# A change to a kernel

A Trainium2 kernel in Tile for eight cores. Each change is traced through the code before it is run; then its result is given, and at the end why.

## The inputs

From the reference program:

~~~python
D_MODEL = 1024
BATCH = 1
SEQ = 512
DEPTH = 2
GRID_W = 64
CTX_LEN = 256
HEAD_DIM = 64
GQA_Q_HEADS = 8
GQA_KV_HEADS = 2
GQA_GROUP = GQA_Q_HEADS // GQA_KV_HEADS
DIFF_HEADS = 4
DIFF_V_DIM = 2 * HEAD_DIM
CONV_CH = 512
CONV_WIDTH = 31
D_FF = -(-8 * D_MODEL // (3 * 256)) * 256
Q_BLOCK = 128
ROPE_THETA = 10000.0
EPS = 1e-6
ATTN_SCALE = HEAD_DIM ** -0.5
GQA_Q_W = GQA_Q_HEADS * HEAD_DIM
GQA_KV_W = GQA_KV_HEADS * HEAD_DIM
DIFF_QK_W = DIFF_HEADS * 2 * HEAD_DIM
DIFF_V_W = DIFF_HEADS * DIFF_V_DIM
CONV_IN_W = 2 * CONV_CH
IN_WIDTHS = (GQA_Q_W, GQA_KV_W, GQA_KV_W, DIFF_QK_W, DIFF_QK_W, DIFF_V_W, CONV_IN_W)
D_IN = sum(IN_WIDTHS)
IN_OFFSETS = tuple(int(v) for v in np.cumsum(IN_WIDTHS)[:-1])
N_BRANCH = 3
kernel_name = "hybrid_gqa_diffattn_conformer_prefix_dit"
~~~

The reference program's inputs, by name, type and shape, before any split over the cores:

~~~text
x: bfloat16 [1, 512, 1024]
c: bfloat16 [1, 1024]
ctx: bfloat16 [1, 256, 1024]
c_ctx: bfloat16 [1024]
w_mod: bfloat16 [2, 1024, 6144]
b_mod: bfloat16 [2, 6144]
g_norm1: bfloat16 [2, 1024]
w_in: bfloat16 [2, 1024, 3328]
w_gate: bfloat16 [2, 1024, 3072]
b_gate: bfloat16 [2, 3072]
g_q_gqa: bfloat16 [2, 64]
g_k_gqa: bfloat16 [2, 64]
g_q_diff: bfloat16 [2, 64]
g_k_diff: bfloat16 [2, 64]
lambda_q1: bfloat16 [2, 64]
lambda_k1: bfloat16 [2, 64]
lambda_q2: bfloat16 [2, 64]
lambda_k2: bfloat16 [2, 64]
g_subln: bfloat16 [2, 128]
w_dw: bfloat16 [2, 31, 512]
b_dw: bfloat16 [2, 512]
g_conv_ln: bfloat16 [2, 512]
b_conv_ln: bfloat16 [2, 512]
w_a: bfloat16 [2, 512, 1024]
w_b: bfloat16 [2, 512, 1024]
w_c: bfloat16 [2, 512, 1024]
w_out: bfloat16 [2, 1024, 1024]
g_norm2: bfloat16 [2, 1024]
w_ffn_in: bfloat16 [2, 1024, 5632]
w_ffn_out: bfloat16 [2, 2816, 1024]
~~~

## The kernel

This version passes the check below. Parts that the changes do not touch are left out, as marked.

~~~python
import math
import ml_dtypes
import numpy as np
from concourse import bass, mybir
AF = mybir.ActivationFunctionType
ALU = mybir.AluOpType
AX = mybir.AxisListType
BF = mybir.dt.bfloat16
F32 = mybir.dt.float32
I32 = mybir.dt.int32
FR = mybir.dt.float32r
G8 = [list(range(8))]
W8 = ("core_a", "core_b", "hbm")
EPS = 1e-6
D = 1024
NT = 768
CT = 256
FF = 2816
FS = 352
def input_shard_spec():
    return {
        "x": (None, None, W8),
# ... lines 23 to 35 left out
def _rope_table():
    t = np.arange(512)
    row, col = (t // 64).astype(np.float32), (t % 64).astype(np.float32)
    inv = (10000.0 ** (-np.arange(16, dtype=np.float32) / 16)).astype(np.float32)
    ang = np.stack([row[:, None] * inv, col[:, None] * inv], axis=1)
    c, s = np.cos(ang), np.sin(ang)
    cc = np.stack([c, c], axis=2).reshape(512, 64)
    ss = np.stack([-s, s], axis=2).reshape(512, 64)
    return np.concatenate([cc, ss], axis=1).astype(np.float32)
def kernel(tc, ins, outs):
    Kernel(tc, ins, outs).run()
class Kernel:
    def __init__(self, tc, ins, outs):
        self.tc, self.nc, self.ins, self.out = tc, tc.nc, ins, outs[0]
        self.cm = None
        self.recent = []
    def open_block(self, name, sems, bufs, skip=0):
        if self.cm is not None:
            self.cm.__exit__(None, None, None)
        self.r = {k: pool.tile(shape, dt, name=f"r_{name}_{k}", **kw) for k, (pool, shape, dt, kw) in bufs.items()}
        self.cm = self.tc.collective(
            replica_groups=G8, shared_outs=[t[:] for t in self.r.values()], sems=sems + skip, stream=name
        )
        self.cc = self.cm.__enter__()
        self.free = list(self.cc.sems)[skip:]
    def close_block(self):
        self.cm.__exit__(None, None, None)
        self.cm = None
    def send(self, *transfers):
        sem = self.free.pop(0)
        tot = 0
        for dst, src, pat, sizes in transfers:
            tot += self.cc.remote_dma_broadcast_einops(dst, src, remote_sem=sem, repeat=pat, sizes=sizes)
        self.cc.wait_inc(sem, tot, acquire=[t[0] for t in transfers])
    def load(self, out, in_, pace=None):
        nc = self.nc
        if pace is not None:
            if len(self.recent) >= pace:
                nc.sync.keepalive_nop([nc.sync.lower_ap(self.recent[-pace])])
            self.recent.append(out)
        nc.sync.dma_start(out=out, in_=in_)
    def fence(self, ap):
        self.nc.sync.keepalive_nop([self.nc.sync.lower_ap(ap)])
    def psA(self):
        return self.pA.tile([128, 2, 512], F32, name="psA", tag="A")
    def psS(self):
        return self.pS.tile([128, 512], F32, name="psS", tag="S")
    def psT(self):
        return self.pS.tile([128, 1024], BF, name="psT", tag="S")
    def warm(self, n):
        ps = self.psS()
        for _ in range(n):
            self.nc.tensor.matmul(ps[:], lhsT=self.idb[:], rhs=self.wsrc[:], start=True, stop=True)
    def rsqrt(self, v, n, eps):
        y = self.sb.tile([128, n], F32, name="rs_y", tag=f"rs_y{n}", bufs=3)
        x = self.sb.tile([128, n], F32, name="rs_x", tag=f"rs_x{n}", bufs=3)
        self.nc.gpsimd.tensor_scalar(out=x[:], in0=v, scalar1=eps, scalar2=None, op0=ALU.add)
        self.nc.gpsimd.tensor_tensor(out=y[:], in0=x[:], in1=self.mhalf[:, 0:n], op=ALU.pow)
        return y
    def run(self):
        tc = self.tc
# ... lines 97 to 101 left out
        ):
            with tc.sbuf_pool(name="p0", bufs=1) as self.ph:
                self.setup()
                self.open_b0()
                for c in range(3):
                    self.norm_a(0, c, f"sr{c}")
                list(self.mods(0, [0, 1]))
                self.weights0()
                self.stagger(self.norm_b(0, 0, c, f"sr{c}", f"hT{c}") for c in range(3))
                self.warm(10)
                self.setup2()
                self.project(0)
            with tc.sbuf_pool(name="p1", bufs=1, reuse_waits="tile") as self.ph:
                self.recent = []
                self.weights2(0)
                self.tab1 = self.tables(1)
                next(self.tab1)
                self.weights3(0)
                self.wmod(0, [2, 3, 4, 5])
                self.weights1()
                self.wmod(1, [0, 1, 2])
                self.attention(0)
                self.ffn_phase(0)
                self.project(1)
                self.attention(1)
                self.ffn_phase(1)
    def open_b0(self):
        sb = self.sb
        b = {f"sr{c}": (sb, [128, 8, 2], F32, {"tag": f"sr{c}"}) for c in range(3)}
        b.update({f"hT{c}": (self.ph, [128, 8, CT], FR, {}) for c in range(3)})
        self.open_block("b0", 6, b, skip=40)
    def open_attn(self, l):
        sb = self.sb
        lat = l == 1
        chunks = (1, 2) if lat else (0, 1, 2)
        b = {}
        if not lat:
            b["csr0"] = (sb, [128, 8, 4], F32, {"tag": "csr0"})
        b["csr1"] = (sb, [128, 8, 8], F32, {"tag": "csr1"})
        for c in chunks:
            b[f"og{c}"] = (sb, [128, 4, CT], BF, {"tag": f"og{c}"})
            b[f"od{c}"] = (sb, [128, 8, 128], BF, {"tag": f"od{c}"})
            b[f"oc{c}"] = (sb, [128, 4, CT], BF, {"tag": f"oc{c}"})
        self.open_block(f"at{l}", (len(chunks) * 3 + (1 if lat else 2)), b)
    def open_ffn(self, l):
        sb, ph = self.sb, self.ph
        chunks = (1, 2) if l else (0, 1, 2)
        b = {}
        for c in chunks:
            b[f"m{c}"] = (ph, [128, 8, CT], BF, {"tag": f"hT{c}_0"})
            b[f"sr{c}"] = (sb, [128, 8, 2], F32, {"tag": f"sr{c}"})
            b[f"h{c}"] = (ph, [128, 8, CT], BF, {"tag": f"hT{c}_1"})
        for c in chunks[:2]:
            b[f"f{c}"] = (ph, [128, 8, 2, CT], BF, {"tag": "hr", "bufs": 2})
            b[f"fb{c}"] = (ph, [128, 6, CT], BF, {"tag": "hrb", "bufs": 2})
        n = len(chunks) * 3 + 2
        if l:
            b["x1"] = (ph, [128, 8, 2, 128], BF, {"tag": "hT0_0"})
# ... lines 160 to 162 left out
    def open_next(self):
        sb, ph = self.sb, self.ph
        b = {"f2": (ph, [128, 8, 2, CT], BF, {"tag": "hr", "bufs": 2}), "fb2": (ph, [128, 6, CT], BF, {"tag": "hrb", "bufs": 2})}
        for c in range(3):
            b[f"sr{c}"] = (sb, [128, 8, 2], F32, {"tag": f"sr{c}"})
            b[f"hT{c}"] = (ph, [128, 8, CT], BF, {"tag": f"hT{c}_0"})
        self.open_block("nx", 7, b)
    def setup(self):
        nc, sb, ins = self.nc, self.sb, self.ins
        pid = self.spid = nc.sync.partition_id()
        self.par = nc.tensor.partition_id() % 2
        self.apar = nc.scalar.partition_id() % 2
        load = self.load
# ... lines 176 to 178 left out
        W = self.W = [{}, {}]
        self.idb = sb.tile([128, 128], BF, name="idb")
        load(self.idb[:], idb_d[:, :])
        xin = self.ph.tile([128, 6, 128], BF, name="xin")
        load(xin[:, 0:2, :], ins["ctx"][0].rearrange("(b p) f -> p b f", p=128))
        load(xin[:, 2:6, :], ins["x"][0].rearrange("(b p) f -> p b f", p=128))
        cin = self.ph.tile([16, 128], BF, name="cin")
        load(cin[0:8, :], ins["c"][0].rearrange("(k p) -> k p", p=128))
        load(cin[8:16, :], ins["c_ctx"].rearrange("(k p) -> k p", p=128))
        vrow = self.ph.tile([16, 128], BF, name="vrow")
        load(vrow[0:12, :], ins["b_mod"].rearrange("l (q n) -> (l q) n", q=6)[:, bass.ds(pid * 128, 128)])
        load(vrow[12:14, :], ins["g_norm1"][:, :])
        load(vrow[14:16, :], ins["g_norm2"][:, :])
        self.idf = sb.tile([128, 128], F32, name="idf")
        load(self.idf[:], idf_d[:, :])
        self.wmod(0, [0, 1])
        self.onesb = sb.tile([128, 1], BF, name="onesb")
        nc.vector.memset(self.onesb[:], 1.0)
        onesf = self.ph.tile([128, 192], F32, name="onesf0")
        nc.gpsimd.memset(onesf[:], 0.0)
        nc.gpsimd.memset(onesf[:, 64:192], 1.0)
        self.onesr = sb.tile([128, 128], FR, name="onesr")
        nc.vector.tensor_copy(self.onesr[:], onesf[:, 64:192])
        self.half = sb.tile([128, 2, 128], FR, name="half")
# ... lines 203 to 206 left out
        self.mhalf = sb.tile([128, 10], F32, name="mhalf")
        nc.gpsimd.memset(self.mhalf[:], -0.5)
        self.wsrc = sb.tile([128, 512], BF, name="wsrc")
        nc.vector.memset(self.wsrc[:], 0.0)
        self.mask2 = sb.tile([128, 2], F32, name="mask2")
# ... lines 212 to 214 left out
        csil = self.ph.tile([16, 2, 128], BF, name="csil")
        cth = self.ph.tile([16, 128], F32, name="cth")
        nc.scalar.activation(out=cth[:], in_=cin[:], func=AF.Tanh, scale=0.5)
        nc.vector.scalar_tensor_tensor(out=cth[:], in0=cth[:], scalar=1.0, in1=cin[:], op0=ALU.add, op1=ALU.mult)
        nc.vector.tensor_scalar_mul(out=cth[:], in0=cth[:], scalar1=0.5)
        nc.vector.tensor_copy(csil[:, 0], cth[:])
        nc.vector.tensor_tensor(out=csil[:, 1], in0=cth[:], in1=csil[:, 0], op=ALU.subtract)
        self.cT = sb.tile([128, 8, 4], BF, name="cT")
# ... lines 223 to 231 left out
        self.vec = sb.tile([128, 90], F32, name="vec")
        nc.vector.tensor_copy(self.vec[:, 0:16], pv[:, 0:16])
        self.xf = sb.tile([128, NT], F32, name="xf")
# ... lines 235 to 239 left out
        self.mod = [sb.tile([128, 6, 2], F32, name=f"mod{l}") for l in range(2)]
        self.aa = [sb.tile([128, 2, 2], F32, name=f"aa{l}") for l in range(2)]
        self.gtm = [sb.tile([128, 2, 2], F32, name=f"gtm{l}") for l in range(2)]
    def setup2(self):
        nc, sb, ins = self.nc, self.sb, self.ins
        pid = self.spid
        load = self.load
        tab = self.tables(0)
        next(tab)
        vrow2 = self.ph.tile([6, 128], BF, name="vrow2")
        load(vrow2[0:6, :], ins["b_gate"].rearrange("l (q n) -> (l q) n", q=3)[:, bass.ds(pid * 128, 128)])
        vrow3 = self.ph.tile([68, 2, 64], BF, name="vrow3")
# ... lines 252 to 255 left out
        gsub = self.ph.tile([128, 2, 128], BF, name="gsub")
        load(gsub[:], ins["g_subln"][:, :].partition_broadcast(128))
        lamt = self.ph.tile([128, 4, 2, 64], BF, name="lamt")
# ... lines 259 to 262 left out
        self.tab0 = tab
        self.idr = sb.tile([128, 128], FR, name="idr")
        nc.vector.tensor_copy(self.idr[:], self.idf[:])
        self.k0 = sb.tile([64, NT], FR, name="k0")
        self.q0 = sb.tile([64, NT], FR, name="q0")
        self.kd = sb.tile([128, NT], FR, name="kd")
        self.qd = sb.tile([128, 384], FR, name="qd")
        self.vg = sb.tile([128, 6, 64], BF, name="vg")
        self.vd = sb.tile([128, 6, 128], BF, name="vd")
        self.ul = sb.tile([128, 512 + 30], BF, name="ul")
        self.uc = sb.tile([128, 256 + 30], BF, name="uc")
# ... lines 274 to 277 left out
    def _setup3(self, vrow2, vrow3, gsub, lamt):
        nc, sb = self.nc, self.sb
# ... lines 280 to 284 left out
        wh = sb.tile([128, 62], F32, name="wh")
        nc.vector.tensor_scalar_mul(out=wh[:], in0=self.vec[:, 28:90], scalar1=0.5)
        id2 = sb.tile([128, 64], F32, name="id2")
        nc.vector.tensor_tensor(out=id2[:], in0=self.idf[:, 0:64], in1=self.idf[:, 64:128], op=ALU.add)
        self.wh, self.id2 = wh, id2
        self.hb = sb.tile([128, 6], F32, name="hb")
        nc.vector.tensor_scalar_mul(out=self.hb[:], in0=self.vec[:, 16:22], scalar1=0.5)
        self.lnh = sb.tile([128, 4], F32, name="lnh")
# ... lines 293 to 295 left out
        for l in range(2):
            lam_init = 0.8 - 0.6 * math.exp(-0.3 * l)
            gsl = sb.tile([128, 128], F32, name=f"gsl{l}")
            nc.vector.tensor_scalar_mul(out=gsl[:], in0=gsub[:, l, :], scalar1=1.0 - lam_init)
            self.gsubs.append(gsl)
            lp = self.ph.tile([128, 2, 64], F32, name=f"lp{l}")
            ld = self.ph.tile([128, 2], F32, name=f"ld{l}")
# ... lines 303 to 306 left out
            nl = sb.tile([128, 1], F32, name=f"nl{l}")
# ... lines 308 to 311 left out
        self.wd = [self.build_wd(0)]
    def wmod(self, l, qs):
        W = self.W[l].setdefault("mod", {})
        src = self.ins["w_mod"][l].rearrange("(k p) (q n) -> q p k n", p=128, q=6)
        for q in qs:
            W[q] = self.ph.tile([128, 8, 128], BF, name=f"wmod{l}_{q}", tag="wst", bufs=4 if l == 0 and q < 2 else 3)
            self.load(W[q][:], src[q][:, :, bass.ds(self.spid * 128, 128)], pace=3)
# ... lines 319 to 332 left out
    def gate_cols(self, l):
        wg = self.ins["w_gate"][l].rearrange("(k p) (q n) -> q p k n", p=128, q=3)
        return [wg[q][:, :, bass.ds(self.spid * 128, 128)] for q in range(3)]
    def weights0(self):
        nc, w, ph = self.nc, self.W[0], self.ph
        w["qkv"] = ph.tile([128, 8, 448], FR, name="wqkv0")
        w["dq"] = ph.tile([128, 8, 128], FR, name="wdq0")
        w["cv"] = ph.tile([128, 8, 128], FR, name="wcv0")
        w["g"] = ph.tile([128, 3, 8, 128], FR, name="wg0")
        c = self.win_cols(0)
        def stage(dst, *srcs):
            st = ph.tile([128, 8, 128], BF, name="wst", tag="wst", bufs=4)
            o = 0
            for s in srcs:
                n = s.shape[-1]
                self.load(st[:, :, o : o + n], s, pace=3)
                o += n
            return lambda: nc.scalar.copy(dst, st[:, :, 0:o])
# ... lines 351 to 359 left out
    def weights1(self):
        w, ph = self.W[1], self.ph
        w["qkv"] = ph.tile([128, 8, 448], BF, name="wqkv1")
        w["dq"] = ph.tile([128, 8, 128], BF, name="wdq1")
        w["cv"] = ph.tile([128, 8, 128], BF, name="wcv1")
        w["g"] = ph.tile([128, 3, 8, 128], BF, name="wg1")
# ... lines 366 to 376 left out
    def weights2(self, l):
        w, ins = self.W[l], self.ins
        for nm in ("w_a", "w_b", "w_c"):
            t = w[nm] = self.ph.tile([128, 4, 128], BF, name=f"{nm}{l}", tag=nm)
            if nm == "w_b":
                self.load(t[:], ins[nm][l].rearrange("(h p) n -> p h n", p=128), pace=3)
            else:
                src = ins[nm][l].rearrange("(R a b) n -> a R b n", R=8, a=4)
                for a in range(4):
                    self.load(t[:, a, :], src[a], pace=3)
        w["out"] = self.ph.tile([128, 8, 128], BF, name=f"wout{l}", tag="wout")
        self.load(w["out"][:], ins["w_out"][l].rearrange("(k p) n -> p k n", p=128), pace=3)
    def weights3(self, l):
        w, ins = self.W[l], self.ins
        fin = ins["w_ffn_in"][l].rearrange("(k p) n -> p k n", p=128)
        w["fi"] = self.ph.tile([128, 8, 2, FS], BF, name=f"wfi{l}", tag="wfi")
        self.load(w["fi"][:, :, 0, :], fin[:, :, bass.ds(self.spid * FS, FS)], pace=3)
        self.load(w["fi"][:, :, 1, :], fin[:, :, bass.ds(self.spid * FS + FF, FS)], pace=3)
        w["fo"] = self.ph.tile([128, 8, 2, 128], BF, name=f"wfo{l}", tag="wfo")
        w["fo2"] = self.ph.tile([128, 6, 128], BF, name=f"wfo2{l}", tag="wfo2")
        srci = ins["w_ffn_out"][l].rearrange("(R i) n -> i R n", R=8)
        for k in range(2):
            self.load(w["fo"][:, :, k, :], srci[k * 128 : (k + 1) * 128], pace=3)
        srcr = ins["w_ffn_out"][l].rearrange("(R i) n -> R i n", R=8)
        for a in range(6):
            self.load(w["fo2"][:, a, :], srcr[:, 256 + a * 16 : 272 + a * 16, :], pace=3)
    def tables(self, l):
        nc, sb, ph = self.nc, self.sb, self.ph
        rr = ph.tile([128, 6, 128], F32, name="rr", tag="mm", bufs=2)
        gg = ph.tile([128, 2, 4, 64], F32, name="gg", tag="mm", bufs=2)
        gb = ph.tile([128, 4, 64], BF, name="gb", tag="gb")
# ... lines 408 to 411 left out
        src = self.rope_d.rearrange("(c r p) n -> p c r n", r=2, p=128)
# ... lines 413 to 422 left out
        CG = sb.tile([128, 2, 10, 64], F32, name=f"CG{l}", tag="CG")
        SG = sb.tile([128, 2, 10, 64], F32, name=f"SG{l}", tag="SG")
        GC = sb.tile([128, 10, 64], F32, name=f"GC{l}", tag="GC")
# ... lines 426 to 447 left out
    def build_wd(self, l):
        wd = self.sb.tile([128, 31, 64], BF, name=f"wd{l}", tag="wd")
        self.nc.vector.tensor_tensor(
            out=wd[:],
            in0=self.id2[:].unsqueeze(1).to_broadcast([128, 31, 64]),
            in1=self.wh[:, l * 31 : (l + 1) * 31].unsqueeze(2).to_broadcast([128, 31, 64]),
            op=ALU.mult,
        )
        return wd
    def mods(self, l, qs):
        nc = self.nc
        q0, n = qs[0], len(qs)
        pm = self.psS()
        for i, q in enumerate(qs):
            for k in range(8):
                nc.tensor.matmul(
                    pm[:, 4 * i : 4 * i + 4], lhsT=self.W[l]["mod"][q][:, k, :], rhs=self.cT[:, k, :], start=(k == 0), stop=(k == 7)
                )
        yield
        m = self.mod[l]
        mv = m[:, q0 : q0 + n, :]
        pv = pm[:, 0 : 4 * n].rearrange("p (q v s) -> p q v s", v=2, s=2)
        nc.vector.tensor_tensor(
            out=mv, in0=pv[:, :, 0, :], in1=self.vec[:, l * 6 + q0 : l * 6 + q0 + n].unsqueeze(2).to_broadcast([128, n, 2]), op=ALU.add
        )
        nc.vector.tensor_tensor(out=mv, in0=pv[:, :, 1, :], in1=mv, op=ALU.add)
        if 1 in qs:
            self.scale_col(l, 0)
        if 4 in qs:
            self.scale_col(l, 1)
        if 5 in qs:
            for i, q in ((0, 2), (1, 5)):
                nc.vector.tensor_scalar_mul(out=self.gtm[l][:, i, :], in0=m[:, q, :], scalar1=0.5)
        yield
    def scale_col(self, l, i):
        nc = self.nc
        nc.vector.tensor_scalar(
            out=self.aa[l][:, i, :],
            in0=self.mod[l][:, 1 + 3 * i, :],
            scalar1=1.0,
            scalar2=self.vec[:, 12 + 2 * i + l : 13 + 2 * i + l],
            op0=ALU.add,
            op1=ALU.mult,
        )
    def norm_a(self, i, c, key):
        nc, sb = self.nc, self.sb
        xs = self.xf[:, c * CT : (c + 1) * CT]
        sq = sb.tile([128, CT], BF, name="sq", tag="sq", bufs=2)
        nc.scalar.activation(out=sq[:], in_=xs, func=AF.Square, scale=1.0 / 32)
        ps = self.psS()
        for b in range(2):
            nc.tensor.matmul(ps[:, b : b + 1], lhsT=sq[:, b * 128 : (b + 1) * 128], rhs=self.onesb[:], start=True, stop=True)
        st = sb.tile([128, 2], F32, name="st", tag="st", bufs=3)
        nc.vector.tensor_copy(st[:], ps[:, 0:2])
        self.send((self.r[key][:], st[:], "R p f -> S p R f", None))
    def norm_b(self, l, i, c, key, dst):
        nc, sb = self.nc, self.sb
        s = 1 if c == 0 else 0
        xs = self.xf[:, c * CT : (c + 1) * CT]
        ss = sb.tile([128, 2], F32, name="ss", tag="ss", bufs=3)
        nc.vector.tensor_reduce(out=ss[:], in_=self.r[key][:].rearrange("p r b -> p b r"), axis=AX.X, op=ALU.add)
        rs = self.rsqrt(ss[:], 2, EPS)
        yield
        dg = sb.tile([128, 2, 128], FR, name="dg", tag="dg", bufs=2)
        for b in range(2):
            nc.vector.tensor_scalar(out=dg[:, b], in0=self.idf[:], scalar1=rs[:, b : b + 1], scalar2=None, op0=ALU.mult)
        pb = self.psS()
        nc.tensor.matmul(pb[:, 0:CT], lhsT=self.onesr[:], rhs=dg[:].rearrange("p b t -> p (b t)"), start=True, stop=True)
        yield
        hf = sb.tile([128, CT], F32, name="hf", tag="hf")
        nc.vector.scalar_tensor_tensor(
            out=hf[:], in0=xs, scalar=self.aa[l][:, i, s : s + 1], in1=pb[:, 0:CT], op0=ALU.mult, op1=ALU.mult
        )
        wide = l == 0 and i == 0
        ho = sb.tile([128, CT], FR if wide else BF, name="ho", tag="ho", bufs=2)
        nc.vector.tensor_scalar(out=ho[:], in0=hf[:], scalar1=self.mod[l][:, 3 * i, s : s + 1], scalar2=None, op0=ALU.add)
        self.send((self.r[dst][:], ho[:], "R p f -> S p R f", None))
        yield
    def stagger(self, gens):
        gens = list(gens)
        n = len(gens)
        for t in range(n + 2):
            for i in range(n - 1, -1, -1):
                if 0 <= t - i < 3:
                    next(gens[i])
    def qkv_mm(self, l, c, hT, queries):
        nc, sb, ph, w = self.nc, self.sb, self.ph, self.W[l]
        ps = self.psA()
        for b in range(2):
            lt = lambda k: hT[:, k, b * 128 : (b + 1) * 128]
            for k in range(8):
                nc.tensor.matmul(
                    ps[:, 0, b * 256 : (b + 1) * 256], lhsT=lt(k), rhs=w["qkv"][:, k, 0:256], start=(k == 0), stop=(k == 7)
                )
            for k in range(8):
                nc.tensor.matmul(
                    ps[:, 1, 128 + b * 192 : 320 + b * 192], lhsT=lt(k), rhs=w["qkv"][:, k, 256:448], start=(k == 0), stop=(k == 7)
                )
        n = 8
        if queries:
            n = 10
            if l == 0:
                hq = ph.tile([128, 8, 128], FR, name="hq", tag="hq")
                nc.scalar.copy(hq[:], hT[:, :, bass.ds(self.apar * 128, 128)])
            for k in range(8):
                nc.tensor.matmul(
                    ps[:, 1, 0:128],
                    lhsT=hq[:, k, :] if l == 0 else hT[:, k, bass.ds(self.par * 128, 128)],
                    rhs=w["dq"][:, k, :],
                    start=(k == 0),
                    stop=(k == 7),
                )
        return ps, n
    def qkv_post(self, l, c, ps, n):
        nc, sb, ph = self.nc, self.sb, self.ph
        pf = ps[:].rearrange("p a b -> p (a b)")
        pq = pf[:, 0 : n * 64]
        d3 = lambda a: a.rearrange("p (n d) -> p n d", d=64)
        sc = ph.tile([128, 3, 640], F32, name="sc", tag="hr", bufs=2)
        nc.scalar.activation(out=sc[:, 0, 0 : n * 64], in_=pq, func=AF.Square, scale=0.125)
        pv = ps[:, 1, 128:512].rearrange("p (b v) -> p b v", b=2)
        nc.scalar.copy(self.vg[:, 2 * c : 2 * c + 2, 0:64], pv[:, :, 0:64])
        nc.scalar.copy(self.vd[:, 2 * c : 2 * c + 2, 0:128], pv[:, :, 64:192])
        ss = sb.tile([128, n], F32, name="qss", tag=f"qss{n}", bufs=2)
        nc.vector.tensor_reduce(out=ss[:], in_=d3(sc[:, 0, 0 : n * 64]), axis=AX.X, op=ALU.add)
        rs = self.rsqrt(ss[:], n, EPS)
        yield
        xn = sc[:, 0, 0 : n * 64]
        nc.vector.tensor_tensor(out=d3(xn), in0=d3(pq), in1=rs[:].unsqueeze(2).to_broadcast([128, n, 64]), op=ALU.mult)
        mm = ph.tile([128, 2, 640], FR, name="mm", tag="mm", bufs=2)
        m1, t2 = mm[:, 0], mm[:, 1]
        tab = self.GC[:] if c == 0 else self.CG[:, c - 1]
        nc.vector.tensor_tensor(out=d3(m1[:, 0 : n * 64]), in0=d3(xn), in1=tab[:, 0:n, :], op=ALU.mult)
        parts = [m1]
        if c:
            v = lambda a: a.rearrange("p (g h f) -> p g h f", h=2, f=16)
            sg = self.SG[:, c - 1].rearrange("p n d -> p (n d)")
            for h in range(2):
                nc.vector.tensor_tensor(
                    out=v(t2[:, 0 : n * 64])[:, :, h, :],
                    in0=v(xn)[:, :, 1 - h, :],
                    in1=v(sg[:, 0 : n * 64])[:, :, h, :],
                    op=ALU.mult,
                )
            parts.append(t2)
        yield parts
    def qkv_tr(self, l, c, parts, queries):
        nc = self.nc
        pt = self.psA()
        blocks = [(0, 0), (256, 128), (128, 256), (384, 384)] + ([(512, 512)] if queries else [])
        ptf = pt[:].rearrange("p a b -> p (a b)")
        for src, dst in blocks:
            for j, m in enumerate(parts):
                nc.tensor.matmul(
                    ptf[:, dst : dst + 128], lhsT=m[:, src : src + 128], rhs=self.idr[:], start=(j == 0), stop=(j == len(parts) - 1)
                )
        tok = slice(c * CT, (c + 1) * CT)
        nc.scalar.copy(self.kd[:, tok], ptf[:, 256:512])
        nc.scalar.copy(self.k0[:, tok], ptf[64:128, 0:256])
        if queries:
            nc.scalar.copy(self.qd[:, c * 128 : (c + 1) * 128], ptf[:, 512:640])
            nc.scalar.copy(self.q0[:, tok], ptf[0:64, 0:256])
    def conv_in(self, l, c, hT):
        nc, sb, w = self.nc, self.sb, self.W[l]
        ps = self.psS()
        for k in range(8):
            nc.tensor.matmul(ps[:, 0:CT], lhsT=w["cv"][:, k, :], rhs=hT[:, k, :], start=(k == 0), stop=(k == 7))
        tg = sb.tile([64, CT], F32, name="cvt", tag="cvt")
        nc.scalar.activation(out=tg[:], in_=ps[64:128, 0:CT], func=AF.Tanh, scale=0.5)
        u = self.uc if c == 0 else self.ul
        o = 15 + (0 if c == 0 else (c - 1) * CT)
        for h in range(2):
            nc.vector.scalar_tensor_tensor(
                out=u[64 * h : 64 * h + 64, o : o + CT], in0=tg[:], scalar=1.0, in1=ps[0:64, 0:CT], op0=ALU.add, op1=ALU.mult
            )
    def conv_unit(self, l, lat):
        nc, sb = self.nc, self.sb
        u = self.ul if lat else self.uc
        hs = 256 if lat else 128
        nb = hs // 128
        wd = self.wd[l]
        ps = [self.psS(), self.psS()]
        for tt in range(16):
            for r in range(2):
# ... lines 632 to 634 left out
                for h in range(2):
                    nc.tensor.matmul(
                        ps[r][64 * h : 64 * h + 64, 0:hs],
                        lhsT=wd[64 * r : 64 * r + 64, t, :],
                        rhs=u[64 * r : 64 * r + 64, h * hs + t : h * hs + t + hs],
                        start=(tt == 0),
# ... lines 641 to 643 left out
        y = sb.tile([128, 2, hs], F32, name="cy", tag=f"cy{int(lat)}")
# ... lines 645 to 647 left out
        yield 1
        pst = self.psS()
        for v in range(2):
            for b in range(nb):
                o = (v * nb + b) * 2
                nc.tensor.matmul(pst[:, o : o + 2], lhsT=y[:, v, b * 128 : (b + 1) * 128], rhs=self.mask2[:], start=True, stop=True)
        n = 2 * nb
        st = sb.tile([128, 2 * n], F32, name="cst", tag="cst", bufs=2)
        nc.vector.tensor_scalar_mul(out=st[:], in0=pst[:, 0 : 2 * n], scalar1=1.0 / 512)
        self.send((self.r[f"csr{int(lat)}"][:], st[:], "R p f -> S p R f", None))
        yield 1
        yield 1
        sr = self.r[f"csr{int(lat)}"]
        ss = sb.tile([128, 2, n], F32, name="css", tag="css", bufs=2)
        nc.vector.tensor_reduce(
            out=ss[:].rearrange("p v n -> p (v n)"), in_=sr[:].rearrange("p r n -> p n r"), axis=AX.X, op=ALU.add
        )
        var = sb.tile([128, n], F32, name="cvar", tag="cvar", bufs=2)
# ... lines 666 to 670 left out
        rm = sb.tile([128, n], F32, name="crm", tag="crm", bufs=2)
        nc.vector.tensor_tensor(out=rm[:], in0=ss[:, 0], in1=rs[:], op=ALU.mult)
        pb = self.psS()[:].rearrange("p (v t) -> p v t", v=2)
        for v, sc in enumerate((rs, rm)):
            dg = sb.tile([128, 4, 128], FR, name="cdg", tag="cdg")
            for j in range(n):
                nc.vector.tensor_scalar(out=dg[:, (j % 2) * nb + j // 2], in0=self.idf[:], scalar1=sc[:, j : j + 1], scalar2=None, op0=ALU.mult)
            for h in range(2):
                nc.tensor.matmul(
                    pb[:, v, 0:hs],
                    lhsT=self.half[:, h],
                    rhs=dg[:, h * nb : (h + 1) * nb].rearrange("p b t -> p (b t)"),
                    start=(h == 0),
                    stop=(h == 1),
                )
        yield 1
        z = sb.tile([128, hs], F32, name="cz", tag="cz")
# ... lines 688 to 692 left out
        th = sb.tile([128, hs], F32, name="cth2", tag="cth2")
        nc.scalar.activation(out=th[:], in_=z[:], func=AF.Tanh)
        yield 1
        o = sb.tile([128, hs], BF, name="co", tag="co", bufs=2)
        nc.vector.scalar_tensor_tensor(out=o[:], in0=th[:], scalar=1.0, in1=z[:], op0=ALU.add, op1=ALU.mult)
        pat = "R (a b) f -> S (R b) a f"
        if lat:
            for h in range(2):
                self.send((self.r[f"oc{1 + h}"][:], o[64 * h : 64 * h + 64, :], pat, {"a": 4}))
        else:
            oc = self.r["oc0"]
            self.send((oc[:, :, 0:128], o[0:64, :], pat, {"a": 4}), (oc[:, :, 128:256], o[64:128, :], pat, {"a": 4}))
    def score(self, q, k, nkey):
        nc, sb = self.nc, self.sb
        ps = self.psA()
        pf = ps[:].rearrange("p a b -> p (a b)")
        for s0 in range(0, nkey, 512):
            s1 = min(nkey, s0 + 512)
            nc.tensor.matmul(pf[:, s0:s1], lhsT=q, rhs=k[:, s0:s1], start=True, stop=True)
        return pf[:, 0:nkey]
    def rowmax(self, pf):
        mx = self.sb.tile([128, 1], F32, name="mx", tag="mx", bufs=4)
        self.nc.vector.reduce_max(mx[:], pf, axis=AX.X, negate=True)
        return mx
    def expo(self, pf, mx, p):
        sm = self.sb.tile([128, 1], F32, name="sm", tag="sm", bufs=4)
        self.nc.scalar.activation(out=p, in_=pf, func=AF.Exp, bias=mx[:], accum_out=sm[:])
        return sm
    def recip(self, sm):
        r = self.sb.tile([128, 1], F32, name="rc", tag="rc", bufs=4)
        self.nc.vector.reciprocal(r[:], sm[:])
        return r
    def flip(self, p, nk):
        pt = self.psT()
        for t in range(nk):
            self.nc.tensor.transpose(pt[:, t * 128 : (t + 1) * 128], p[:, t * 128 : (t + 1) * 128], self.idb[:])
        return pt
    def unflip(self, pt, nk):
        pT = self.sb.tile([128, 768], BF, name="pT", tag="pT", bufs=2)
        h = nk * 64
        self.nc.vector.tensor_copy(pT[:, 0:h], pt[:, 0:h])
        self.nc.scalar.copy(pT[:, h : 2 * h], pt[:, h : 2 * h])
        return pT
    def gqa_unit(self, l, c, b):
        nc, sb = self.nc, self.sb
        nk = 2 if c == 0 else 6
        n = nk * 128
        t0 = c * CT + b * 128
        pf = self.score(self.q0[:, t0 : t0 + 128], self.k0, n)
        yield
        mx = self.rowmax(pf)
        yield
        p = sb.tile([128, NT], BF, name="pe", tag="pe", bufs=3)
        sm = self.expo(pf, mx, p[:, 0:n])
        yield
        r = self.recip(sm)
        nc.vector.tensor_scalar(out=p[:, 0:n], in0=p[:, 0:n], scalar1=r[:], scalar2=None, op0=ALU.mult)
        pt = self.flip(p, nk)
        yield
        pT = self.unflip(pt, nk)
        yield
        if b == 0:
            self.pog = self.psS()
        po = self.pog[0:64, b * 128 : (b + 1) * 128]
        for t in range(nk):
            nc.tensor.matmul(po, lhsT=self.vg[:, t, :], rhs=pT[:, t * 128 : (t + 1) * 128], start=(t == 0), stop=(t == nk - 1))
        yield
        if b == 1:
            ogs = sb.tile([64, CT], BF, name="ogs", tag="ogs", bufs=2)
            nc.scalar.copy(ogs[:], self.pog[0:64, 0:CT])
            self.send((self.r[f"og{c}"][:], ogs[:], "R (a b) f -> S (R b) a f", {"a": 4}))
        yield
    def diff_unit(self, l, c, m):
        nc, sb = self.nc, self.sb
        nk = 2 if c == 0 else 6
        n = nk * 128
        if m == 0:
            self.pp[c] = self.ph.tile([128, 2, NT], F32, name="pp", tag="hr", bufs=2)
        pp = self.pp[c]
        rows = slice(64 * m, 64 * m + 64)
        pf = self.score(self.qd[rows, c * 128 : (c + 1) * 128], self.kd[rows], n)
        yield
        mx = self.rowmax(pf)
# ... lines 776 to 782 left out
                yield
        nc.vector.tensor_tensor(out=r[:], in0=r[:], in1=self.nlam[l][:], op=ALU.mult)
        p = sb.tile([128, NT], BF, name="pe", tag="pe", bufs=3)
        nc.vector.scalar_tensor_tensor(
            out=p[:, 0:n], in0=pp[:, 1, 0:n], scalar=r[:], in1=pp[:, 0, 0:n], op0=ALU.mult, op1=ALU.add
        )
        pt = self.flip(p, nk)
        yield
        pT = self.unflip(pt, nk)
        yield
        po = self.psS()
        for t in range(nk):
            nc.tensor.matmul(po[:, 0:128], lhsT=pT[:, t * 128 : (t + 1) * 128], rhs=self.vd[:, t, :], start=(t == 0), stop=(t == nk - 1))
        sq = sb.tile([128, 128], F32, name="dsq", tag="dsq", bufs=2)
        ss = sb.tile([128, 1], F32, name="dss", tag="dss", bufs=2)
        nc.scalar.activation(out=sq[:], in_=po[:, 0:128], func=AF.Square, scale=1.0 / math.sqrt(128.0), accum_out=ss[:])
        rs = self.rsqrt(ss[:], 1, EPS)
        yield
        db = sb.tile([128, 128], BF, name="db", tag="db", bufs=2)
        nc.vector.scalar_tensor_tensor(out=db[:], in0=po[:, 0:128], scalar=rs[:], in1=self.gsubs[l][:], op0=ALU.mult, op1=ALU.mult)
        pt = self.psT()
        nc.tensor.transpose(pt[:, 0:128], db[:], self.idb[:])
        ods = sb.tile([128, 128], BF, name="ods", tag="ods", bufs=2)
        nc.scalar.copy(ods[:], pt[:, 0:128])
        self.send((self.r[f"od{c}"][:], ods[:], "R p f -> S p R f", None))
        yield
    def attention(self, l):
        chunks = (1, 2) if l else (0, 1, 2)
        self.pp = {}
        units = []
        for c in chunks:
            units += [self.gqa_unit(l, c, 0), self.gqa_unit(l, c, 1), self.diff_unit(l, c, 0), self.diff_unit(l, c, 1)]
        fill = list(self.fillers)
        conv = []
        if not l:
            conv.append(self.conv_unit(l, False))
        conv.append(self.conv_unit(l, True))
        step = lambda i: next(units[i]) if 0 <= i < len(units) else None
        cv = pend = iter(())
        mods = [] if l else [(0, [2]), (0, [3]), (0, [4]), (0, [5])]
        step(0)
        for j in range(len(units) + 4):
            step(j + 1)
            step(j)
            step(j - 2)
            step(j)
            step(j - 1)
            step(j - 2)
            step(j - 3)
            if not next(cv, 0):
                if conv:
                    cv = conv.pop(0)
                    next(cv)
            if fill and j >= 2:
                fill.pop(0)()
            next(pend, None)
            if mods and j >= 3:
                pend = self.mods(*mods.pop(0))
                next(pend)
        for c in [cv] + conv:
            for _ in c:
                pass
        for f in fill:
            f()
        next(pend, None)
        for m in mods:
            list(self.mods(*m))
    def gate(self, l, c, q, hT):
        nc, w = self.nc, self.W[l]
        if q == 0:
            self.tg[c] = self.sb.tile([128, 3, CT], F32, name=f"tg{c}", tag=f"tg{c}")
        ps = self.psS()
        for k in range(8):
            nc.tensor.matmul(ps[:, 0:CT], lhsT=w["g"][:, q, k, :], rhs=hT[:, k, :], start=(k == 0), stop=(k == 7))
        nc.scalar.activation(
            out=self.tg[c][:, q, :], in_=ps[:, 0:CT], func=AF.Tanh, scale=0.5, bias=self.hb[:, l * 3 + q : l * 3 + q + 1]
        )
    def merge(self, l, c):
        nc, sb, w, tg = self.nc, self.sb, self.W[l], self.tg[c]
# ... lines 862 to 865 left out
        )
        for q, (nm, src) in enumerate(srcs):
            ps = self.psS()
            for k in range(4):
                nc.tensor.matmul(ps[:, 0:CT], lhsT=w[nm][:, k, :], rhs=src[:, k, :], start=(k == 0), stop=(k == 3))
            nc.vector.scalar_tensor_tensor(
                out=tg[:, q], in0=tg[:, q, :], scalar=1.0, in1=ps[:, 0:CT], op0=ALU.add, op1=ALU.mult
            )
        nc.vector.tensor_tensor(out=tg[:, 0], in0=tg[:, 0], in1=tg[:, 1], op=ALU.add)
        mg = sb.tile([128, CT], BF, name="mg", tag="mg", bufs=2)
        nc.vector.tensor_tensor(out=mg[:], in0=tg[:, 0], in1=tg[:, 2], op=ALU.add)
        self.send((self.r[f"m{c}"][:], mg[:], "R p f -> S p R f", None))
    def out_proj(self, l, c):
        nc, w = self.nc, self.W[l]
        mr = self.r[f"m{c}"]
        ps = self.psS()
        for k in range(8):
            nc.tensor.matmul(ps[:, 0:CT], lhsT=w["out"][:, k, :], rhs=mr[:, k, :], start=(k == 0), stop=(k == 7))
        return ps
    def residual(self, l, i, c, ps):
        nc = self.nc
        s = 1 if c == 0 else 0
        xs = self.xf[:, c * CT : (c + 1) * CT]
        nc.vector.scalar_tensor_tensor(
            out=xs, in0=ps[:, 0:CT], scalar=self.gtm[l][:, i, s : s + 1], in1=xs, op0=ALU.mult, op1=ALU.add
        )
    def ffn_in(self, l, c, hT, tab):
        nc, sb, w = self.nc, self.sb, self.W[l]
        hid = sb.tile([128, 3, CT], BF, name="hid", tag="hid", bufs=2)
        for j in range(3):
            n = 128 if j < 2 else 96
            ps = self.psS()[:].rearrange("p (g t) -> p g t", g=2)
            for g in range(2):
                for k in range(8):
                    nc.tensor.matmul(
                        ps[0:n, g, :], lhsT=w["fi"][:, k, g, j * 128 : j * 128 + n], rhs=hT[:, k, :], start=(k == 0), stop=(k == 7)
                    )
            th = self.ph.tile([128, CT], F32, name="fth", tag="fth")
            nc.scalar.activation(out=th[0:n], in_=ps[0:n, 0, :], func=AF.Tanh, scale=0.5)
            s = self.ph.tile([128, CT], F32, name="fs", tag="fs", bufs=2)
            nc.vector.scalar_tensor_tensor(out=s[0:n], in0=th[0:n], scalar=1.0, in1=ps[0:n, 0, :], op0=ALU.add, op1=ALU.mult)
            nc.vector.tensor_tensor(out=hid[0:n, j], in0=s[0:n], in1=ps[0:n, 1, :], op=ALU.mult)
            next(tab, None)
        return hid
    def ffn_send(self, c, hid):
        f, fb = self.r[f"f{c}"], self.r[f"fb{c}"]
        self.send(
            (f[:], hid[:, 0:2, :], "R p k f -> S p R k f", None),
            (fb[:], hid[0:96, 2, :], "R (a b) f -> S (R b) a f", {"a": 6}),
        )
        return f, fb
    def ffn_out(self, l, c, hr, hr2):
        nc, w = self.nc, self.W[l]
        ps = self.psS()
        n = 0
        for r in range(8):
            for k in range(2):
                nc.tensor.matmul(ps[:, 0:CT], lhsT=w["fo"][:, r, k, :], rhs=hr[:, r, k, :], start=(n == 0), stop=False)
                n += 1
        for a in range(6):
            nc.tensor.matmul(ps[:, 0:CT], lhsT=w["fo2"][:, a, :], rhs=hr2[:, a, :], start=False, stop=(a == 5))
        return ps
    def finish(self, c):
        nc, sb = self.nc, self.sb
        xb = sb.tile([128, CT], BF, name="xb", tag="sq", bufs=2)
        nc.scalar.copy(xb[:], self.xf[:, c * CT : (c + 1) * CT])
        pt = self.psT()
        for b in range(2):
            nc.tensor.transpose(pt[:, b * 128 : (b + 1) * 128], xb[:, b * 128 : (b + 1) * 128], self.idb[:])
        xo = sb.tile([128, 2, 128], BF, name="xo", tag="mg", bufs=2)
        nc.vector.tensor_copy(xo[:].rearrange("p b f -> p (b f)"), pt[:, 0:CT])
        xr = self.r[f"x{c}"]
        self.send((xr[:], xo[:], "R p b f -> S p R b f", None))
        for b in range(2):
            t0 = (c - 1) * CT + b * 128
            nc.sync.dma_start(out=self.out[0, t0 : t0 + 128, :].rearrange("p (r f) -> p r f", r=8), in_=xr[:, :, b, :])
    def project(self, l):
        hT = {c: self.r[f"hT{c}"] for c in range(3)}
        self.tg = {}
        q = lambda c: not (l == 1 and c == 0)
        first = l == 0
        post, parts = {}, {}
        def mm(c):
            post[c] = self.qkv_post(l, c, *self.qkv_mm(l, c, hT[c], q(c)))
        def post_a(c):
            next(post[c])
        def post_b(c):
            parts[c] = next(post[c])
        tr = lambda c: self.qkv_tr(l, c, parts[c], q(c))
        cin = lambda c: self.conv_in(l, c, hT[c])
        gate = lambda c, i: self.gate(l, c, i, hT[c])
        gl = [(c, i) for c in ((0, 1, 2) if first else (1, 2)) for i in range(3)]
        def g():
            gate(*gl.pop(0))
        mm(0)
        post_a(0)
        if first:
            list(self.tab0)
            s3 = self.setup3()
            self.cast_cv()
            casts = self.cast_g()
        mm(1)
        post_b(0)
        post_a(1)
        tr(0)
        if first:
            cin(0)
            casts[0]()
        mm(2)
        if first:
            next(s3)
        post_b(1)
        if first:
            next(s3)
        post_a(2)
        tr(1)
        if first:
            casts[1]()
            casts[2]()
        cin(1)
        g()
        g()
        g()
        self.open_attn(l)
        if first:
            list(s3)
        post_b(2)
        cin(2)
        if first:
            g()
            g()
        tr(2)
        while first and gl:
            g()
        self.fillers = [lambda c=c, i=i: gate(c, i) for c, i in gl]
    def ffn_phase(self, l):
        chunks = (1, 2) if l else (0, 1, 2)
        self.ro = self.r
        self.open_ffn(l)
        for c in chunks:
            self.merge(l, c)
        ps = {}
        prev = None
        def close(c):
            self.residual(l, 0, c, ps[c])
            self.norm_a(1, c, f"sr{c}")
        for c in chunks:
            ps[c] = self.out_proj(l, c)
            if prev is not None:
                close(prev)
            prev = c
        close(prev)
        hid, f = {}, {}
        tab = iter(())
        if l == 0:
            tab = self.tab1
            list(self.mods(1, [0, 1, 2]))
            self.wmod(1, [3, 4, 5])
            self.weights2(1)
        self.stagger(self.norm_b(l, 1, c, f"sr{c}", f"h{c}") for c in chunks)
        for c in chunks:
            hid[c] = self.ffn_in(l, c, self.r[f"h{c}"], tab)
            if c == 2 and l == 0:
                self.open_next()
            f[c] = self.ffn_send(c, hid[c])
        if l == 0:
            for c in (0, 1):
                ps[c] = self.ffn_out(l, c, *f[c])
            for c in (0, 1):
                self.residual(l, 1, c, ps[c])
                self.norm_a(0, c, f"sr{c}")
            list(self.mods(1, [3, 4, 5]))
            nb = [self.norm_b(1, 0, c, f"sr{c}", f"hT{c}") for c in range(3)]
            next(nb[0])
            next(nb[1])
            next(nb[0])
            next(nb[0])
            ps[2] = self.ffn_out(l, 2, *f[2])
            next(nb[1])
            next(nb[1])
            self.residual(l, 1, 2, ps[2])
            self.norm_a(0, 2, "sr2")
            for _ in range(3):
                next(nb[2])
            self.weights3(1)
            list(tab)
            self.wd.append(self.build_wd(1))
        else:
            for c in chunks:
                ps[c] = self.ffn_out(l, c, *f[c])
                self.residual(l, 1, c, ps[c])
                self.finish(c)
            self.close_block()
~~~

## The check

Each version is built for the chip and then run in the instruction-level simulator with its race detector on. The run must end, and the outputs must be finite and agree with the reference within bounds. A version can fail by a data race, a semaphore race, a deadlock, NaN or inf, wrong values, a read of memory that it has not written, or a refusal by the build. The simulator fills memory that was never written with NaN and refuses most reads of bytes that still belong to an earlier tile. Tile gives a tile its slot at its first write; tiles of one tag take their slots in the order in which the code first writes them, while other ready work may be reordered; a deadlock over slots is found when the kernel is built. The race detector takes semaphore waits and drains, with what follows from them, as order. Queue order serves between TensorE's matmuls and transposes, except in the row-tile case below; on another engine it does not order a compute instruction's write after an earlier compute instruction's read, whatever the distance. It also counts as data races, when nothing orders them, two engines on one PSUM bank and 32-partition quadrant, reads included; two matmuls from different row tiles of one tiling mode into one bank and quadrant; and two Pool instructions in which different Q7 cores both read or both write the same 16 partitions, the cores being counted from each operand's start partition. A wait on an engine's compute instruction covers its earlier compute instructions. Most reads of SBUF or PSUM bytes last written under another tensor's name are refused, padding included.

## Change 1, to the kernel above

~~~diff
--- before.py
+++ after.py
@@ -122,7 +122,7 @@
                 self.wmod(1, [0, 1, 2])
                 self.attention(0)
                 self.ffn_phase(0)
-                self.project(1)
+                self.project(1, self.late)
                 self.attention(1)
                 self.ffn_phase(1)
     def open_b0(self):
@@ -593,19 +593,19 @@
         yield parts
     def qkv_tr(self, l, c, parts, queries):
         nc = self.nc
-        pt = self.psA()
-        blocks = [(0, 0), (256, 128), (128, 256), (384, 384)] + ([(512, 512)] if queries else [])
-        ptf = pt[:].rearrange("p a b -> p (a b)")
-        for src, dst in blocks:
+        ptf = self.psS()
+        pq = self.psS() if queries else None
+        blocks = [(0, ptf, 0), (256, ptf, 128), (128, ptf, 256), (384, ptf, 384)] + ([(512, pq, 0)] if queries else [])
+        for src, pt, dst in blocks:
             for j, m in enumerate(parts):
                 nc.tensor.matmul(
-                    ptf[:, dst : dst + 128], lhsT=m[:, src : src + 128], rhs=self.idr[:], start=(j == 0), stop=(j == len(parts) - 1)
+                    pt[:, dst : dst + 128], lhsT=m[:, src : src + 128], rhs=self.idr[:], start=(j == 0), stop=(j == len(parts) - 1)
                 )
         tok = slice(c * CT, (c + 1) * CT)
         nc.scalar.copy(self.kd[:, tok], ptf[:, 256:512])
         nc.scalar.copy(self.k0[:, tok], ptf[64:128, 0:256])
         if queries:
-            nc.scalar.copy(self.qd[:, c * 128 : (c + 1) * 128], ptf[:, 512:640])
+            nc.scalar.copy(self.qd[:, c * 128 : (c + 1) * 128], pq[:, 0:128])
             nc.scalar.copy(self.q0[:, tok], ptf[0:64, 0:256])
     def conv_in(self, l, c, hT):
         nc, sb, w = self.nc, self.sb, self.W[l]
@@ -728,11 +728,13 @@
             self.nc.tensor.transpose(pt[:, t * 128 : (t + 1) * 128], p[:, t * 128 : (t + 1) * 128], self.idb[:])
         return pt
     def unflip(self, pt, nk):
-        pT = self.sb.tile([128, 768], BF, name="pT", tag="pT", bufs=2)
-        h = nk * 64
-        self.nc.vector.tensor_copy(pT[:, 0:h], pt[:, 0:h])
-        self.nc.scalar.copy(pT[:, h : 2 * h], pt[:, h : 2 * h])
-        return pT
+        h = nk // 2
+        a = self.sb.tile([128, 3, 128], BF, name="pTa", tag="pTa", bufs=2)
+        b = self.sb.tile([128, 3, 128], BF, name="pTb", tag="pTb", bufs=2)
+        v = pt[:].rearrange("p (n t) -> p n t", t=128)
+        self.nc.vector.tensor_copy(a[:, 0:h], v[:, 0:h])
+        self.nc.scalar.copy(b[:, 0:h], v[:, h : 2 * h])
+        return [a[:, t] for t in range(h)] + [b[:, t] for t in range(h)]
     def gqa_unit(self, l, c, b):
         nc, sb = self.nc, self.sb
         nk = 2 if c == 0 else 6
@@ -755,7 +757,7 @@
             self.pog = self.psS()
         po = self.pog[0:64, b * 128 : (b + 1) * 128]
         for t in range(nk):
-            nc.tensor.matmul(po, lhsT=self.vg[:, t, :], rhs=pT[:, t * 128 : (t + 1) * 128], start=(t == 0), stop=(t == nk - 1))
+            nc.tensor.matmul(po, lhsT=self.vg[:, t, :], rhs=pT[t], start=(t == 0), stop=(t == nk - 1))
         yield
         if b == 1:
             ogs = sb.tile([64, CT], BF, name="ogs", tag="ogs", bufs=2)
@@ -792,7 +794,7 @@
         yield
         po = self.psS()
         for t in range(nk):
-            nc.tensor.matmul(po[:, 0:128], lhsT=pT[:, t * 128 : (t + 1) * 128], rhs=self.vd[:, t, :], start=(t == 0), stop=(t == nk - 1))
+            nc.tensor.matmul(po[:, 0:128], lhsT=pT[t], rhs=self.vd[:, t, :], start=(t == 0), stop=(t == nk - 1))
         sq = sb.tile([128, 128], F32, name="dsq", tag="dsq", bufs=2)
         ss = sb.tile([128, 1], F32, name="dss", tag="dss", bufs=2)
         nc.scalar.activation(out=sq[:], in_=po[:, 0:128], func=AF.Square, scale=1.0 / math.sqrt(128.0), accum_out=ss[:])
@@ -939,7 +941,7 @@
         for b in range(2):
             t0 = (c - 1) * CT + b * 128
             nc.sync.dma_start(out=self.out[0, t0 : t0 + 128, :].rearrange("p (r f) -> p r f", r=8), in_=xr[:, :, b, :])
-    def project(self, l):
+    def project(self, l, late=()):
         hT = {c: self.r[f"hT{c}"] for c in range(3)}
         self.tg = {}
         q = lambda c: not (l == 1 and c == 0)
@@ -958,43 +960,61 @@
         def g():
             gate(*gl.pop(0))
         mm(0)
-        post_a(0)
         if first:
             list(self.tab0)
+            post_a(0)
             s3 = self.setup3()
+            mm(1)
             self.cast_cv()
             casts = self.cast_g()
-        mm(1)
-        post_b(0)
-        post_a(1)
-        tr(0)
-        if first:
+            post_b(0)
+            post_a(1)
+            next(s3)
+            mm(2)
+            casts[0]()
+            tr(0)
+            post_b(1)
+            post_a(2)
             cin(0)
-            casts[0]()
-        mm(2)
-        if first:
-            next(s3)
-        post_b(1)
-        if first:
-            next(s3)
-        post_a(2)
-        tr(1)
-        if first:
             casts[1]()
+            tr(1)
+            g()
+            cin(1)
             casts[2]()
-        cin(1)
-        g()
-        g()
-        g()
-        self.open_attn(l)
-        if first:
-            list(s3)
-        post_b(2)
-        cin(2)
-        if first:
             g()
             g()
-        tr(2)
+            g()
+            cin(2)
+            self.open_attn(l)
+            post_b(2)
+            g()
+            g()
+            tr(2)
+            list(s3)
+        else:
+            for _ in late:
+                pass
+            post_a(0)
+            mm(1)
+            post_b(0)
+            post_a(1)
+            mm(2)
+            tr(0)
+            post_b(1)
+            post_a(2)
+            self.fence(hT[2][:])
+            self.weights2(1)
+            self.weights3(1)
+            cin(1)
+            tr(1)
+            self.wd.append(self.build_wd(1))
+            cin(2)
+            g()
+            g()
+            g()
+            self.open_attn(l)
+            post_b(2)
+            tr(2)
         while first and gl:
             g()
         self.fillers = [lambda c=c, i=i: gate(c, i) for c, i in gl]
@@ -1020,9 +1040,10 @@
         if l == 0:
             tab = self.tab1
             list(self.mods(1, [0, 1, 2]))
+        self.stagger(self.norm_b(l, 1, c, f"sr{c}", f"h{c}") for c in chunks)
+        if l == 0:
+            self.fence(self.r["h2"][:])
             self.wmod(1, [3, 4, 5])
-            self.weights2(1)
-        self.stagger(self.norm_b(l, 1, c, f"sr{c}", f"h{c}") for c in chunks)
         for c in chunks:
             hid[c] = self.ffn_in(l, c, self.r[f"h{c}"], tab)
             if c == 2 and l == 0:
@@ -1034,22 +1055,12 @@
             for c in (0, 1):
                 self.residual(l, 1, c, ps[c])
                 self.norm_a(0, c, f"sr{c}")
-            list(self.mods(1, [3, 4, 5]))
-            nb = [self.norm_b(1, 0, c, f"sr{c}", f"hT{c}") for c in range(3)]
-            next(nb[0])
-            next(nb[1])
-            next(nb[0])
-            next(nb[0])
             ps[2] = self.ffn_out(l, 2, *f[2])
-            next(nb[1])
-            next(nb[1])
             self.residual(l, 1, 2, ps[2])
             self.norm_a(0, 2, "sr2")
-            for _ in range(3):
-                next(nb[2])
-            self.weights3(1)
-            list(tab)
-            self.wd.append(self.build_wd(1))
+            list(self.mods(1, [3, 4, 5]))
+            self.stagger(self.norm_b(1, 0, c, f"sr{c}", f"hT{c}") for c in range(2))
+            self.late = self.norm_b(1, 0, 2, "sr2", "hT2")
         else:
             for c in chunks:
                 ps[c] = self.ffn_out(l, c, *f[c])
~~~

### Trace

1. Hunks in order.
 - `run`: `self.project(1, self.late)`.
 - `qkv_tr`: one two-bank psA tile becomes one or two one-bank psS tiles (tag S).
 - `unflip`: one `pT` becomes `pTa` and `pTb`, [128,3,128] BF, two buffers each, returned as a list of slices; two consumers index `pT[t]`.
 - `project`: new orders for both layers; one `next(s3)` instead of two; `open_attn` moves; layer 1 runs `late`, a fence, `weights2(1)`, `weights3(1)` and `build_wd(1)`.
 - `ffn_phase(0)`: the stagger comes before `fence(h2)` and `wmod(1,[3,4,5])`; `ffn_out` for chunk 2 is earlier; `list(tab)` is removed; the third `norm_b` becomes `self.late`.

2. `late`. `self.late = self.norm_b(1, 0, 2, "sr2", "hT2")` runs no body until project(1). Which block does `self.r` name then? `open_next` is the last block opened before it, and `open_attn(1)` comes after `for _ in late`. So `self.r["sr2"]` and `self.r["hT2"]` belong to block nx. Semaphores: `open_block("nx", 7, b)`; sends are f2 (one for two transfers), sr0, sr1, sr2, hT0, hT1, hT2, which is seven. `self.free.pop(0)` never runs dry, and all seven precede the exit of nx. The loop exhausts three yields, so the third step's send is emitted before mm(2) reads hT2. Closed.

3. The two-generator `stagger`: n=2, t=0..3. t=0 runs g0; t=1 runs g1, g0; t=2 runs g1, g0; t=3 runs g1. Each gets three steps. Its `aa[1][:,0]` and `mod[1][:,0]` come from `mods(1, [0, 1, 2])` earlier. Closed.

4. `qkv_tr`. Blocks 0, 256, 128, 384 go to columns 0, 128, 256, 384 of `ptf`, ending at column 512, exactly one bank; `pq` takes 128 columns. The copies read 256:512, 64:128 by 0:256, 0:64 by 0:256 and `pq[:, 0:128]`, the same data as before. Does a `start` spoil a neighbouring group? Each block's group of one or two matmuls ends before the next starts, so cleared bits cover only finished sums, and the Trainium skill's PSUM page says only bits are cleared, not data. For l=1, c=0, `pq` is None and both uses sit under `if queries`. Slots: two S tiles live together; the pS depth is left out, but `conv_unit` already holds `[self.psS(), self.psS()]` and then needs others, and nothing in project holds an S tile across a later request. No cycle results.

5. psA rotation. Orders are mm(0), mm(1), post_b(0), mm(2), post_b(1). The reads of ps(0) end in post_b(0), before mm(2). With two A slots no first write waits on a later instruction of the same tag. Tag `hr` (2): sc(2) comes with post_a(2), after post_b(0) and post_b(1), which end sc(0) and sc(1). Tag `mm` (2): parts(0) end at tr(0), and post_b(2) comes after tr(1). Layer 0's rr and gg use ends when `list(self.tab0)` finishes, before post_b(0). Closed.

6. `unflip`. psT is [128,1024] BF, v is [128,8,128]. nk=2: h=1, `a[:, 0:1]` from v 0:1 and b from v 1:2; the list has two entries. nk=6: h=3, six entries in order t=0..5. The unread two thirds of a and b at nk=2 are never touched. Vector and scalar both read one bank of `pt`, as two instructions that Tile orders by its bank tracking. The outputs are SBUF BF, legal for both engines. Bytes: 2·2·768 = 3072, equal to 2·1536. Each slice [128,128] is a legal lhsT or rhs. Closed.

7. One `next(s3)` before `g()`. `gate` reads `self.hb`, made inside `_setup3`. Does the first yield come after it? The printed run from `wh` to the allocation of `lnh` has no yield; lines 280-284 and 293-295 are left out. A yield in the former would leave `hb` undefined. The page cannot decide; this remains a risk. The rest (`gsubs`, `nlam`, `self.wd`) is ready by `list(s3)`, still inside p0 and before attention(0).

8. Casts in layer 0. `cast_cv` precedes `cin(0)`. `g()` first uses q=0, after casts[0] and casts[1]; the q=2 gate is the third call, after casts[2]. The gl list has nine entries: one, three and two `g()` calls, then the while loop drains three. Staging slots: `cast_cv` and casts still follow their own loads in code, and nothing moved ahead of them on ScalarE needs a staged weight that they release. No cycle in the printed part.

9. Removed `list(tab)`. `tab1` had one `next` in run, then `ffn_in` calls `next(tab, None)` three times for each of three chunks, nine in all. If `tables` has more than nine yields after the first, layer 1's CG, SG or GC stays partly unwritten. Lines 426-447 are left out, so this also stays open. Nine steps are ample for three tables if yields are per table or per chunk.

10. Loads and fences. `fence(self.r["h2"][:])` follows the stagger that sent h2, and its arrival does not depend on wmod(1,3..5), whose first use is `mods(1, [3, 4, 5])` later. The wst tag has three slots: wmod(1,0..2) are read by `mods(1, [0, 1, 2])` before the fence; the pacing nops read recent[-3], namely wmod(1,0), 1 and 2, each ahead of the write that takes over its slot. `weights2(1)` paces on wmod(1,3..5), and no wst tile follows. Its slots w_a to wout were last read in merge and out_proj of layer 0, and wfi, wfo, wfo2 in ffn_in and ffn_out of layer 0, all earlier in code. Both sets are written before attention(1) ends and ffn_phase(1) reads them.

11. `fence(hT[2][:])` comes after `late` and mm(2), so hT2 has a writer under that name. The nop waits on its arrival, which no later sync load gates. `build_wd(1)` reuses tag wd after attention(0)'s last reads and before `conv_unit(1)`; `self.wd` then has index 1. Closed.

12. `open_attn` moves. project reads hT through the captured dict, not `self.r`; no send of b0 or nx is issued after it. In layer 1 the filler count stays three of six gates. `residual` for chunk 2 still precedes `norm_a(0, 2)`, and gtm is not read by layer 1 until later. Closed.

13. Weighing. No printed line gives a race, a cycle or a wrong index. Two points rest on unseen yields: `hb` after one `next(s3)`, and nine steps finishing `tab1`. The riskiest new access is the delayed hT2 send, closed by `for _ in late` standing before `open_attn(1)` with seven semaphores for seven sends. The forecast is that it passes.

Verdict before the run: it passes the check (chance of passing: 73 in 100).

### Result

The version passed the check.

## Why change 1 passed

A near version deadlocked:

~~~text
concourse.bass_interp.DeadlockException: Deadlock detected!
Tile mm_505 (needed by I-506, InstTensorTensor from kernel.py::580) is waiting for a slot of tag 'mm' (without tag= or offset=, a tile's tag is its name) of pool 'p0' (bufs=2); all of that tag's slots are held by gg_337, rr_336.
If the tiles on a line above must be live at the same time, raise bufs= for their tag or give some of them another tag.
Core 0, ins I-512, InstTensorReduce from kernel.py::572 deadlocked waiting for instruction I-506, InstTensorTensor from kernel.py::580 to start in instruction I-512
[cut]
~~~

From that version to this one:

~~~diff
--- before.py
+++ after.py
@@ -962,6 +962,6 @@
         mm(0)
         if first:
+            list(self.tab0)
             post_a(0)
-            next(self.tab0)
             s3 = self.setup3()
             mm(1)
@@ -971,5 +971,4 @@
             post_a(1)
             next(s3)
-            list(self.tab0)
             mm(2)
             casts[0]()
@@ -1008,5 +1007,4 @@
             self.weights3(1)
             cin(1)
-            list(self.tab1)
             tr(1)
             self.wd.append(self.build_wd(1))
~~~

The weakest place is the slots of tag `mm`. `tables` gives `rr` and `gg` that tag with `bufs=2`, and in pool p0 `qkv_post` needs the same tag for its own `mm` tile. By the check's rules, a slot goes out at first write in code order, so post_b(0) can write only after a table tile has been released by its last reader.

The new order keeps this right: `list(self.tab0)` stands directly after `mm(0)`, before `post_a(0)`. All table readers are therefore issued before the first `mm` write.

The near version took one `next(self.tab0)` after `post_a(0)` and left `list(self.tab0)` until after `post_b(0)`, `post_a(1)` and `next(s3)`. Its message says `mm_505` waits while `gg_337` and `rr_336` hold all the slots. I-506, at line 580, is the `m1` multiply of post_b(0), the first write of its `mm` tile, and I-512, at line 572, is the `tensor_reduce` of post_a(1), which waits for I-506 to start. The remaining steps of `tab0` come later in the code, and the release of `rr` and `gg` was not reached; the lines that read them are left out, so the engine of those reads is not shown. Tile found the cycle while building.

For layer 1, `tab1` is advanced nine times by `next(tab, None)` in `ffn_in`, and the passing run shows that this suffices there.

The trace in hindsight. The forecast was right. Step 5 decided it: it names `rr` and `gg` and says their use ends when `list(self.tab0)` finishes, before post_b(0). Step 13 ranked the hT2 send as riskiest instead.

Step 4 is false in "nothing in project holds an S tile across a later request": in `qkv_tr`, `ptf` is still unread when `pq` is first written, so it is held across that request.

Step 5's "two A slots" and step 9's "ample" rested on left-out lines, as did step 7's doubt. The pass settles that one `next(s3)` makes `hb` in time and that nine steps complete `tab1` for layer 1. Simulator only; a chip was not run.

To carry over. When generator steps are reordered among tiles that share a tag and all of that tag's slots are held, check that the last readers of one of the tiles holding them are issued before the first write of the next tile of that tag.
